# A change to a kernel

A Trainium2 kernel in Tile. Each change is traced through the code before it is run; then its result is given, and at the end why.

## The inputs

From the reference program:

~~~python
D_MODEL = 1024
BATCH = 1
SEQ = 1024
DEPTH = 1
DEC_BATCH = 8
DEC_SEQ = 1
PAST_LEN = 8192
PAGE_SIZE = 128
R_HEADS = 8
R_HEAD_DIM = 64
R_WIDTH = R_HEADS * R_HEAD_DIM
W_LORA = 64
A_LORA = 64
G_LORA = 128
R_GN_EPS = 64e-5
M_HEADS = 4
M_HEAD_DIM = 128
M_WIDTH = M_HEADS * M_HEAD_DIM
CONV_W = 4
MLSTM_CHUNK = 64
M_GN_EPS = 1e-5
D_FF = 4 * D_MODEL
RMS_EPS = 1e-6
R_SHIFT_COLS = 3 * R_WIDTH + W_LORA + A_LORA + G_LORA
M_COLS = 3 * M_WIDTH + 2 * M_HEADS
GATE_COLS = 2 * D_MODEL
IN_COLS = R_SHIFT_COLS + M_COLS + GATE_COLS
F32 = jnp.float32
kernel_name = 'rwkv7_mlstm_gated_hybrid_step'
_first_inputs = setup_inputs
_narrow_inputs = setup_inputs
~~~

The reference program's inputs, by name, type and shape:

~~~text
x_prompt: float32 [1, 1024, 1024]
x_sample: float32 [8, 1, 1024]
state_rwkv_shift: float32 [1, 8, 1024]
state_rwkv_wkv: float32 [1, 8, 8, 64, 64]
state_mlstm_C: float32 [1, 8, 4, 128, 128]
state_mlstm_n: float32 [1, 8, 4, 128]
state_mlstm_m: float32 [1, 8, 4]
state_mlstm_conv: float32 [1, 8, 3, 512]
norm_mix_g: float32 [1, 1024]
w_in: float32 [1, 1024, 5384]
r_mu: float32 [1, 1792]
r_w0: float32 [1, 512]
r_w2: float32 [1, 64, 512]
r_a0: float32 [1, 512]
r_a2: float32 [1, 64, 512]
r_g2: float32 [1, 128, 512]
r_kk: float32 [1, 512]
r_ka: float32 [1, 512]
r_rk: float32 [1, 8, 64]
r_gn_w: float32 [1, 512]
r_gn_b: float32 [1, 512]
r_up: float32 [1, 512, 1024]
m_conv_w: float32 [1, 4, 512]
m_conv_b: float32 [1, 512]
m_wq: float32 [1, 4, 128, 128]
m_wk: float32 [1, 4, 128, 128]
m_i_b: float32 [1, 4]
m_f_b: float32 [1, 4]
m_gn_w: float32 [1, 512]
m_skip: float32 [1, 512]
m_up: float32 [1, 512, 1024]
gate_b: float32 [1, 2048]
w_out: float32 [1, 1024, 1024]
norm_ffn_g: float32 [1, 1024]
ffn_w1: float32 [1, 1024, 4096]
ffn_w2: float32 [1, 4096, 1024]
norm_final_g: float32 [1024]
~~~

## The kernel

This version passes the check below. Parts that the changes do not touch are left out, as marked.

~~~python
import math
from contextlib import ExitStack
import concourse.bass as bass
import concourse.tile as tile
from concourse import mybir
from concourse._compat import with_exitstack
F32 = mybir.dt.float32
F32R = mybir.dt.float32r
AF = mybir.ActivationFunctionType
ALU = mybir.AluOpType
PSUM = bass.MemoryType.PSUM
DRAM = bass.MemoryType.DRAM
D = 1024
T = 1024
NS = 8
NT = T + NS
NX = NT + NS
KD = D // 128
FF = 4 * D
RH, RD = 8, 64
MH, MD = 4, 128
C = 64
NB = 4
BT = NB * C
GN = 344
GROUPS = [(0, 344), (344, 688), (688, 1032)]
RGROUPS = [(0, 344), (344, 688), (688, 1040)]
KAPPA = math.exp(-0.5)
RMS_EPS = 1e-6
R_GN_EPS = 64e-5
M_GN_EPS = 1e-5
PCOLS = {}
_off = 0
for _n, _w in [("mu", 14), ("w0", 4), ("a0", 4), ("kk", 4), ("ka", 4), ("rk", 4), ("gnw", 4), ("gnb", 4),
               ("cw", 16), ("cb", 4), ("mgnw", 4), ("mskip", 4), ("gateb", 16), ("g1", 8), ("g2", 8), ("g3", 8),
               ("ib", 1), ("fb", 1)]:
    PCOLS[_n] = _off
    _off += _w
NPAR = _off
CCOLS = {}
_off = 0
for _n, _w in [("id", 128), ("mG", 128), ("l2", 64), ("l4", 64), ("l8", 64), ("l16", 64), ("l32", 64), ("m1", 64),
               ("i64", 64), ("ones64", 128), ("ones", 128), ("cm", 128), ("rst", BT)]:
    CCOLS[_n] = _off
    _off += _w
NCON = _off
def host_consts():
    import numpy as np
    c = np.zeros((128, NCON), np.float32)
    def put(name, a):
        c[: a.shape[0], CCOLS[name] : CCOLS[name] + a.shape[1]] = a
    p = np.arange(128)
    s = p % 64
    t = np.arange(64)
    put("id", np.eye(128))
    put("mG", np.concatenate([t[None] > s[:, None], t[None] >= s[:, None]], 1))
    for m in (2, 4, 8, 16, 32):
        put(f"l{m}", (s[:, None] // (2 * m) == t[None] // (2 * m)) & (s[:, None] // m == t[None] // m + 1))
    put("m1", (s[:, None] % 2 == 0) & (t[None] == s[:, None] + 1))
    put("i64", s[:, None] == t[None])
    put("ones64", p[:, None] // 64 == p[None] // 64)
    put("ones", np.ones((128, 128)))
    put("cm", np.where(p[None] >= p[:, None], 0.0, -1e30))
    r = np.ones((128, BT))
    r[:, ::C] = 0
    put("rst", r)
    return c
@with_exitstack
def hybrid_step(ctx: ExitStack, tc: tile.TileContext, I: dict, O: dict):
    nc = tc.nc
    V, S, G, PE = nc.vector, nc.scalar, nc.gpsimd, nc.tensor
    dma = nc.sync.dma_start
    cp = ctx.enter_context(tc.tile_pool(name="cp", bufs=1))
    xp = ctx.enter_context(tc.tile_pool(name="xp", bufs=1))
    wp = ctx.enter_context(tc.tile_pool(name="wp", bufs=2))
    gp = ctx.enter_context(tc.tile_pool(name="gp", bufs=6))
    ps = ctx.enter_context(tc.tile_pool(name="ps", bufs=1, space=PSUM))
    dp = ctx.enter_context(tc.tile_pool(name="dp", bufs=1, space=DRAM))
    con = cp.tile([128, NCON], F32, name="con")
    par = cp.tile([128, NPAR], F32, name="par")
    bias = cp.tile([128, 8], F32, name="bias")
    par2 = cp.tile([128, 18], F32, name="par2")
    xo = cp.tile([128, KD, 9], F32, name="xo")
    d_gate = dp.tile([16, 128, NT], F32, name="d_gate")
    d_yr = dp.tile([4, 128, NT], F32, name="d_yr")
    d_sp = dp.tile([6, NS, 512], F32, name="d_sp")
    d_sy = dp.tile([NS, 512], F32, name="d_sy")
    def P(name, i=0, rows=slice(0, 128)):
        c0 = PCOLS[name] + i
        return par[rows, c0 : c0 + 1]
    def K(name, w, rows=slice(0, 128)):
        c0 = CCOLS[name]
        return con[rows, c0 : c0 + w]
    ident = K("id", 128)
    def mm(out, lhsT, rhs, start, stop):
        PE.matmul(out, lhsT, rhs, start=start, stop=stop)
    def tt(out, a, b, op):
        V.tensor_tensor(out, a, b, op)
    def stt(out, a, s, b, op0, op1):
        V.scalar_tensor_tensor(out, a, s, b, op0, op1)
    def act(out, in_, f, **kw):
        return S.activation(out, in_, f, **kw)
    def log_exp_set(after=None):
        if after is None:
            S.preload_act_table_set("natural_log_exp_and_others")
            return
        with tc.issue_after(after.ins):
            S.preload_act_table_set("natural_log_exp_and_others")
    MUL, ADD, SUB, MAX, MIN = ALU.mult, ALU.add, ALU.subtract, ALU.max, ALU.min
    def bank(tag, name, bufs):
        return ps.tile([128, 512], F32, name=name, tag=tag, bufs=bufs)
    def bmain():
        return bank("mm", "psm", 2)
    def bb():
        return bank("b", "psb", 3)
    def bt():
        return bank("t", "pst", 1)
    def bs():
        return bank("s", "pss", 1)
    def by():
        return bank("y", "psy", 1)
    def gst(name, dt=F32):
        return gp.tile([128, 360], dt, name=name, tag="gst")
    dma(par[:], I["par"])
    log_exp_set()
    for i, v in enumerate([RMS_EPS, R_GN_EPS, M_GN_EPS, 1.0, 10.0 * math.log(2.0)]):
        G.memset(bias[:, i : i + 1], v)
    B_RMS, B_RGN, B_MGN, B_ONE, B_KK = (bias[:, i : i + 1] for i in range(5))
    def wload(src):
        raw = wp.tile([128, KD, 128], F32, name="wraw", tag="wraw")
        dma(raw[:], src)
        return raw
    def wsplit(raw):
        hi = wp.tile([128, KD, 128], F32R, name="whi", tag="whi")
        lo = wp.tile([128, KD, 128], F32R, name="wlo", tag="wlo")
        act(hi[:], raw[:], AF.Copy)
        tt(lo[:], raw[:], hi[:].bitcast(F32), SUB)
        return hi, lo
    def mm3(pt, n, w, ks, acts, c0, first=True, last=True):
        hi, lo = w
        for i, (k, a) in enumerate(zip(ks, acts)):
            xh, xl = a
            f, l = first and i == 0, last and i == len(ks) - 1
            mm(pt[:, :n], hi[:, k, :], xh[:, c0 : c0 + n], f, False)
            mm(pt[:, :n], hi[:, k, :], xl[:, c0 : c0 + n], False, False)
            mm(pt[:, :n], lo[:, k, :], xh[:, c0 : c0 + n], False, l)
    rctx = ExitStack()
    rp = rctx.enter_context(tc.tile_pool(name="rp", bufs=1))
    def R(shape, name, tag=None, bufs=1, dt=F32):
        return rp.tile(shape, dt, name=name, tag=tag or name, bufs=bufs)
    xtags = ["v", "v", "xm", "gt", "so", "vf", "sgf", "rw1"]
    xr = []
    for k in range(KD):
        b = 2 if xtags[k] in ("v", "gt") else 1
        xr.append(R([128, NX], f"xr{k}", tag=xtags[k], bufs=b))
    for g, (c0, c1) in enumerate(RGROUPS):
        for k in range(KD):
            dma(xr[k][:, c0:c1], I["xT"][:, k, c0:c1])
        if g == 0:
            dma(con[:], I["con"])
    xa = []
    for k in range(KD):
        xh = xp.tile([128, NX], F32R, name=f"xh{k}", tag=f"x{2 * k}")
        xl = xp.tile([128, NX], F32R, name=f"xl{k}", tag=f"x{2 * k + 1}")
        xa.append((xh, xl))
    def rms_rstd(src, n, alloc):
        pt = bb()
        for k in range(KD):
            sq = alloc("sq")
            act(sq[:, :n], src(k), AF.Square)
            mm(pt[:, :n], K("ones", 128), sq[:, :n], k == 0, k == KD - 1)
        rs = alloc("rs")
        act(rs[:, :n], pt[:, :n], AF.Ln, scale=1.0 / D, bias=B_RMS)
        act(rs[:, :n], rs[:, :n], AF.Exp, scale=-0.5)
        return rs
    for g, (c0, c1) in enumerate(GROUPS):
        n = c1 - c0
        rs = rms_rstd(lambda k: xr[k][:, c0:c1], n, gst)
        for k in range(KD):
            xh, xl = xa[k]
            xt = gst("xt")
            stt(xt[:, :n], xr[k][:, c0:c1], P("g1", k), rs[:, :n], MUL, MUL)
            act(xh[:, c0:c1], xt[:, :n], AF.Copy)
            tt(xl[:, c0:c1], xt[:, :n], xh[:, c0:c1].bitcast(F32), SUB)
            if g == 2:
                G.tensor_copy(xo[:, k, :], xt[:, n - 9 : n])
                act(xh[:, NT:NX], xr[k][:, NT:NX], AF.Copy)
                tt(xl[:, NT:NX], xr[k][:, NT:NX], xh[:, NT:NX].bitcast(F32), SUB)
    dma(O["xo"], xo[:])
    V.tensor_scalar(par2[:, 0:14], par[:, PCOLS["mu"] : PCOLS["mu"] + 14], -1.0, 1.0, MUL, ADD)
    V.tensor_scalar(par2[:, 14:18], par[:, PCOLS["ka"] : PCOLS["ka"] + 4], -1.0, 1.0, MUL, ADD)
    def evac_shift(dst, ti):
        mu, omu = P("mu", ti), par2[:, ti : ti + 1]
        carry = {}
        def f(g, pt):
            c0, c1 = RGROUPS[g]
            n = min(c1, NT) - c0
            m1 = carry.pop(g, None)
            if m1 is None:
# ... lines 200 to 211 left out
    def evac_copy(dst, off=0):
        def f(g, pt):
            c0, c1 = GROUPS[g]
            act(dst[:, off + c0 : off + c1], pt[:, : c1 - c0], AF.Copy)
        return f
    def evac_gate(ti):
        def f(g, pt):
            c0, c1 = GROUPS[g]
            t = gst("gt")
            act(t[:, : c1 - c0], pt[:, : c1 - c0], AF.Identity, bias=P("gateb", ti))
            dma(d_gate[ti, :, c0:c1], t[:, : c1 - c0])
        return f
    def emit_jobs(js):
        n = len(js)
        raws, ws = {}, {}
        def load(i):
            if i < n and i not in raws:
                raws[i] = js[i]["load"]() if "load" in js[i] else wload(js[i]["src"])
        def split(i):
            if i < n and i not in ws:
                load(i)
                ws[i] = js[i]["split"](raws[i]) if "split" in js[i] else wsplit(raws[i])
        load(0)
        load(1)
        split(0)
        for i, j in enumerate(js):
            load(i + 2)
            split(i + 1)
            w = ws.pop(i)
            raws.pop(i)
            j["run"](w)
            for f in j.get("after", ()):
                f()
    def proj(src, groups, evac, after=(), **kw):
        def run(w):
            for g, (c0, c1) in enumerate(groups):
                pt = bmain()
                mm3(pt, c1 - c0, w, range(KD), xa, c0)
                evac(g, pt)
        return dict(src=src, run=run, after=list(after), **kw)
# ... lines 252 to 257 left out
    def lora_post():
        act(lw[0:64, :], lw[0:64, :], AF.Tanh)
        log_exp_set(act(sxg[:], sxg[:], AF.Sigmoid))
# ... lines 261 to 265 left out
    def rwkv_alloc(hp):
        rt[hp] = R([128, NT], "r", tag=["r", "xm"][hp % 2])
        kt_[hp] = R([128, NT], "k", tag=["k", "so"][hp % 2])
        vt_[hp] = R([128, NT], "v", bufs=2)
# ... lines 270 to 277 left out
        for c0, c1 in GROUPS:
# ... lines 279 to 288 left out
    def rwkv_front(hp, q):
# ... lines 290 to 292 left out
        cs = slice(t0, t0 + n)
        W = BT + NS
# ... lines 295 to 301 left out
        sq = R([128, W], "sqq")
# ... lines 303 to 329 left out
        V.tensor_tensor_scan(c[:], K("rst", BT), sg[:, :BT], 0.0, MUL, ADD)
# ... lines 331 to 334 left out
        act(c3, c3, AF.Exp, scale=KAPPA)
# ... lines 336 to 338 left out
        def v3(x):
            return x.rearrange("p (j t) -> p j t", j=NB)
# ... lines 341 to 361 left out
        pt = bb()
# ... lines 363 to 388 left out
        def bc(name):
            return K(name, 64).unsqueeze(1).to_broadcast([128, NB, 64])
# ... lines 391 to 423 left out
        cs = slice(t0, t0 + n)
# ... lines 425 to 500 left out
        def bk_(i):
            return sv[:, i, :].unsqueeze(1).to_broadcast([128, 8, 64])
# ... lines 503 to 524 left out
        pt = bb()
# ... lines 526 to 530 left out
        def f2(x):
            return x.rearrange("p h b -> p (h b)")
# ... lines 533 to 549 left out
    NH = 512
# ... lines 551 to 558 left out
    MA, MB = slice(0, 4), slice(32, 36)
    MC, MD_ = slice(64, 68), slice(96, 100)
    def mgate_load():
        raw = R([128, KD, 8], "wraw8")
        dma(raw[:], I["wg"])
        return raw
    def mgate_split(raw):
        hi = wp.tile([128, KD, 128], F32R, name="whi", tag="whi")
        lo = wp.tile([128, KD, 128], F32R, name="wlo", tag="wlo")
        G.memset(hi[:].bitcast(F32), 0.0)
        G.memset(lo[:].bitcast(F32), 0.0)
        for i in (0, 1):
            act(hi[:, :, 32 * i : 32 * i + 4], raw[:, :, 4 * i : 4 * i + 4], AF.Copy)
            tt(lo[:, :, 32 * i : 32 * i + 4], raw[:, :, 4 * i : 4 * i + 4], hi[:, :, 32 * i : 32 * i + 4].bitcast(F32), SUB)
        return hi, lo
    def mgate_evac(g, pt):
        c0, c1 = GROUPS[g]
        if g == 0:
            mst["rw1"] = R([128, NT], "rw1")
            mst["rows"] = R([128, T], "rows")
        act(mst["rw1"][MA, c0:c1], pt[MA, : c1 - c0], AF.Identity, bias=P("ib", 0, MA))
        act(mst["rw1"][MB, c0:c1], pt[MB, : c1 - c0], AF.Identity, bias=P("fb", 0, MB))
    def mrows():
        rw, ro = mst["rw1"], mst["rows"]
        li, lf, b, m = rw[MA], rw[MB], rw[MC], rw[MD_]
        tmp = R([128, NT], "mtmp", tag="sgf")
        ta = tmp[MB]
        act(ta, lf, AF.Abs)
        act(ta, ta, AF.Exp, scale=-1.0)
        act(ta, ta, AF.Ln, bias=B_ONE[MB])
        stt(lf, lf, 0.0, ta, MIN, SUB)
        G.memset(ro[:], 0.0)
        V.tensor_tensor_scan(m[:, 0:T], lf[:, 0:T], li[:, 0:T], 0.0, ADD, MAX)
        for j in range(8):
            cs = slice(128 * j, 128 * j + 128)
            V.tensor_tensor_scan(b[:, cs], K("ones", 128, MB), lf[:, cs], 0.0, MUL, ADD)
        tt(ro[MA], li[:, 0:T], b[:, 0:T], SUB)
        tt(ro[MD_], b[:, 0:T], m[:, 0:T], SUB)
        V.tensor_scalar_mul(ro[MC], m[:, 0:T], -1.0)
        mp = R([128, 8], "mp")
        G.memset(mp[:], 0.0)
        V.tensor_copy(mp[MD_, 1:8], m[:, 127 : T - 128 : 128])
        tt(ro[MB].rearrange("p (j t) -> p j t", j=8), ro[MD_].rearrange("p (j t) -> p j t", j=8),
           mp[MD_].unsqueeze(2).to_broadcast([4, 8, 128]), ADD)
        dma(O["pm"], m[:, T - 1 : T])
        for hf in (0, 1):
# ... lines 605 to 607 left out
            p3 = pt[:].rearrange("p (j c) -> p j c", j=4)
            js = slice(4 * hf, 4 * hf + 4)
            V.tensor_copy(gu[:, js, :], p3[:, :, 0:4])
            act(gw[:, js, :], p3[:, :, 32:36], AF.Exp)
            act(ge[:, js, :], p3[:, :, 64:68], AF.Exp)
        pt = bb()
        for h in range(4):
            mm(pt[:, 8 * h : 8 * h + 8], ident[:, 32 + h : 33 + h].to_broadcast([128, 128]), ro[:, 127::128], True, True)
        act(gg[:].rearrange("p h j -> p (h j)"), pt[:, 0:32], AF.Exp)
        sm = R([128, 4, NS], "sm")
        G.memset(sm[:], 0.0)
# ... lines 619 to 631 left out
        pt = bb()
# ... lines 633 to 637 left out
    def mlstm_alloc(h):
        xm = R([128, 3 + NT], "xm")
        so = R([128, NT], "so", tag=["so", "v"][h % 2], bufs=1 + h % 2)
        vf = R([128, NT], "vf", tag=["vf", "v"][h % 2], bufs=1 + h % 2)
        xs = R([128, 4, NS], "xcs", bufs=2)
        wqk = R([128, 2, 128], "wqk", bufs=2)
        G.memset(xm[:, 0:3], 0.0)
        dma(xs[:, 0:3, :], I["conv0"][h])
        dma(wqk[:], I["wqk"][h])
        mst[h] = dict(xm=xm, so=so, vf=vf, xs=xs, wqk=wqk)
    def mlstm_head(h):
# ... lines 649 to 661 left out
        sl = R([128, NT], "sl", tag="sgf")
# ... lines 663 to 750 left out
        pt = bs()
# ... lines 752 to 754 left out
        kk = R([128, NS], "kq")
        act(qq[:], pt[:, 0:8], AF.Copy, scale=qs)
        tt(kk[:], pt[:, 8:16], wi, MUL)
        pt = bs()
        PE.transpose(pt[0:NS, 0:128], kk[:], ident)
        PE.transpose(pt[0:NS, 128:256], vf[:, T:NT], ident)
# ... lines 761 to 773 left out
        dma(O["sn"][h], n0[:])
        nq = R([128, NS], "nq")
        tt(nq[:], n0[:], qq[:], MUL)
        pt = bs()
        for b in range(NS):
            mm(pt[:, b : b + 1], C0[:, b, :], qq[:, b : b + 1], True, True)
        mm(pt[:, 8:16], K("ones", 128), nq[:], True, True)
        hh = R([128, NS], "hh")
        h2 = R([128, NS], "h2")
        act(h2[:], pt[:, 8:16], AF.Abs)
        tt(h2[:], h2[:], em, MAX)
        V.reciprocal(h2[:], h2[:])
        tt(hh[:], pt[:, 0:8], h2[:], MUL)
        pt = bs()
        mm(pt[:, 0:8], K("ones", 128), hh[:], True, True)
        stt(hh[:], pt[:, 0:8], -1.0 / MD, hh[:], MUL, ADD)
        tt(h2[:], hh[:], hh[:], MUL)
        pt = bs()
        mm(pt[:, 0:8], K("ones", 128), h2[:], True, True)
        act(h2[:], pt[:, 0:8], AF.Ln, scale=1.0 / MD, bias=B_MGN)
        act(h2[:], h2[:], AF.Exp, scale=-0.5)
        tt(hh[:], hh[:], h2[:], MUL)
        stt(hh[:], hh[:], P("mgnw", h), sx[:, T:NT], MUL, ADD)
        tt(ym[:, T:NT], hh[:], so[:, T:NT], MUL)
    def gate(i):
        return proj(I["win"][26 + i], GROUPS, evac_gate(i))
    def rj(ti, get, after=()):
        def ev(g, pt):
            evs[ti](g, pt)
        evs = {}
        def run(w):
            evs[ti] = evac_shift(get(), ti)
            for g, (c0, c1) in enumerate(RGROUPS):
                pt = bmain()
                mm3(pt, c1 - c0, w, range(KD), xa, c0)
                evs[ti](g, pt)
        return dict(src=I["win"][ti], run=run, after=list(after))
    def mj(ti, get, off=0, after=()):
        def run(w):
            f = evac_copy(get(), off)
            for g, (c0, c1) in enumerate(GROUPS):
                pt = bmain()
                mm3(pt, c1 - c0, w, range(KD), xa, c0)
                f(g, pt)
        return dict(src=I["win"][ti], run=run, after=list(after))
    def run_gens(*gens):
        gens = list(gens)
        while gens:
            for g in list(gens):
                if next(g, gens) is gens:
                    gens.remove(g)
    def rkv(hp):
        return [rj(hp, lambda: (rwkv_alloc(hp), rt[hp])[1]), rj(4 + hp, lambda: kt_[hp]), rj(8 + hp, lambda: vt_[hp])]
    js = [rj(12, lambda: lw), rj(13, lambda: sxg, after=[lora_post])] + rkv(0)
    js.append(proj(None, GROUPS, mgate_evac, load=mgate_load, split=mgate_split, after=[mrows]))
    gi = 0
    blocks = [(hp, q) for hp in range(4) for q in range(4)]
    def step(i):
        def f():
            if i < len(blocks) and blocks[i][1] == 0:
                rwkv_pre(blocks[i][0])
            gens = []
            if i < len(blocks):
                gens.append(rwkv_front(*blocks[i]))
            if i > 0:
                gens.append(rwkv_back(*blocks[i - 1]))
            run_gens(*gens)
        return f
# ... lines 842 to 851 left out
    for h in range(4):
        js.append(mj(14 + h, lambda h=h: (mlstm_alloc(h), mst[h]["xm"])[1], 3))
        if h == 0:
            js[-1]["after"].append(lambda: next(smp))
        js.append(mj(22 + h, lambda h=h: mst[h]["so"]))
        js.append(mj(18 + h, lambda h=h: mst[h]["vf"], after=[lambda h=h: mlstm_head(h)]))
        if h == 0:
            js[-1]["after"].append(lambda: next(smp, None))
    while gi < 16:
        js.append(gate(gi))
        gi += 1
    emit_jobs(js)
    ya = []
    for k in range(8):
        if k < 4:
            src = R([128, NT], "yr", tag="v", bufs=2)
            dma(src[:], d_yr[k])
        else:
            src = ymt[k - 4]
        yh = xp.tile([128, NX], F32R, name=f"yh{k}", tag=f"x{2 * k}")
        yl = xp.tile([128, NX], F32R, name=f"yl{k}", tag=f"x{2 * k + 1}")
        for c0, c1 in GROUPS:
            act(yh[:, c0:c1], src[:, c0:c1], AF.Copy)
            tt(yl[:, c0:c1], src[:, c0:c1], yh[:, c0:c1].bitcast(F32), SUB)
        ya.append((yh, yl))
    rctx.close()
    lp = ctx.enter_context(tc.tile_pool(name="lp", bufs=1))
    cnt = [0]
    def bl():
        cnt[0] += 1
        return bank("mm", "psm", 2) if cnt[0] % 5 < 2 else bank("b", "psb", 3)
    xres = [lp.tile([128, NT], F32, name=f"xres{k}") for k in range(KD)]
    for k in range(KD):
        dma(xres[k][:], I["xT"][:, k, 0:NT])
    ha = [(lp.tile([128, NT], F32R, name=f"hh{k}", tag=f"h{2 * k}"), lp.tile([128, NT], F32R, name=f"hl{k}", tag=f"h{2 * k + 1}"))
          for k in range(KD)]
    def up_run(m):
        def run(w):
            for g, (c0, c1) in enumerate(GROUPS):
                n = c1 - c0
                gs = []
                for i in (0, 1):
                    t = gst("gl")
                    dma(t[:, :n], d_gate[8 * i + m, :, c0:c1])
                    act(t[:, :n], t[:, :n], AF.Sigmoid)
                    gs.append(t)
                for i in (0, 1):
                    pt = bl()
                    mm3(pt, n, w, range(4 * i, 4 * i + 4), ya[4 * i : 4 * i + 4], c0)
                    tt(gs[i][:, :n], pt[:, :n], gs[i][:, :n], MUL)
                a, b = gs
                tt(a[:, :n], a[:, :n], b[:, :n], ADD)
                hh, hl = ha[m]
                act(hh[:, c0:c1], a[:, :n], AF.Copy)
                tt(hl[:, c0:c1], a[:, :n], hh[:, c0:c1].bitcast(F32), SUB)
        return run
    accs = {}
    def add_sq(m, g):
        c0, c1 = GROUPS[g]
        n = c1 - c0
        if m == 0:
            accs[g] = lp.tile([128, GN], F32, name=f"acc{g}", tag=f"acc{g}")
            act(accs[g][:, :n], xres[m][:, c0:c1], AF.Square)
        else:
            sq = gst("sq2")
            act(sq[:, :n], xres[m][:, c0:c1], AF.Square)
            tt(accs[g][:, :n], accs[g][:, :n], sq[:, :n], ADD)
    def rstd_of(g):
        c0, c1 = GROUPS[g]
        n = c1 - c0
        pt = bs()
        mm(pt[:, :n], K("ones", 128), accs[g][:, :n], True, True)
        rs = accs[g]
        act(rs[:, :n], pt[:, :n], AF.Ln, scale=1.0 / D, bias=B_RMS)
        act(rs[:, :n], rs[:, :n], AF.Exp, scale=-0.5)
        return rs
    def res_run(m, acts, last):
        def run(w):
            for g, (c0, c1) in enumerate(GROUPS):
                n = c1 - c0
                pt = bl()
                mm3(pt, n, w, range(8), acts, c0)
                tt(xres[m][:, c0:c1], xres[m][:, c0:c1], pt[:, :n], ADD)
                if last:
                    add_sq(m, g)
        return run
    hn = []
    def norm2():
        for k in range(KD):
            hn.append((xp.tile([128, NX], F32R, name=f"nh{k}", tag=f"x{2 * k}"), xp.tile([128, NX], F32R, name=f"nl{k}", tag=f"x{2 * k + 1}")))
        for g, (c0, c1) in enumerate(GROUPS):
            n = c1 - c0
            rs = rstd_of(g)
            for k in range(KD):
                t = gst("xt2")
                stt(t[:, :n], xres[k][:, c0:c1], P("g2", k), rs[:, :n], MUL, MUL)
                act(hn[k][0][:, c0:c1], t[:, :n], AF.Copy)
                tt(hn[k][1][:, c0:c1], t[:, :n], hn[k][0][:, c0:c1].bitcast(F32), SUB)
    def ffn1_run(hid, m):
        def run(w):
            hid[m] = (lp.tile([128, NT], F32R, name=f"fh{m}", tag=f"h{2 * m}"), lp.tile([128, NT], F32R, name=f"fl{m}", tag=f"h{2 * m + 1}"))
            for g, (c0, c1) in enumerate(GROUPS):
                n = c1 - c0
                pt = bl()
                mm3(pt, n, w, range(8), hn, c0)
                r, s = gst("rl"), gst("s2")
                act(r[:, :n], pt[:, :n], AF.Relu)
                act(hid[m][0][:, c0:c1], r[:, :n], AF.Square)
                tt(s[:, :n], r[:, :n], r[:, :n], MUL)
                tt(hid[m][1][:, c0:c1], s[:, :n], hid[m][0][:, c0:c1].bitcast(F32), SUB)
        return run
    js = [dict(src=I["wup"][m], run=up_run(m)) for m in range(8)]
    js += [dict(src=I["wout"][m], run=res_run(m, ha, True)) for m in range(8)]
    js[-1]["after"] = [norm2]
    for b in range(4):
        hid = [None] * 8
        js += [dict(src=I["w1"][8 * b + m], run=ffn1_run(hid, m)) for m in range(8)]
        js += [dict(src=I["w2"][b, m], run=res_run(m, hid, b == 3)) for m in range(8)]
    emit_jobs(js)
    for g, (c0, c1) in enumerate(GROUPS):
        n = c1 - c0
        rs = rstd_of(g)
        for k in range(KD):
            t = gst("yo")
            stt(t[:, :n], xres[k][:, c0:c1], P("g3", k), rs[:, :n], MUL, MUL)
            dma(O["yT"][k, :, c0:c1], t[:, :n])
_IN = ["xT", "par", "con", "win", "wg", "lora", "rg2", "wqk", "wup", "wout", "w1", "w2", "s_wkv", "C0", "n0", "m0", "conv0"]
_OUT = {"yT": (8, 128, NT), "xo": (128, 8, 9), "pwkv": (4, 128, 64), "swkv": (64, 64, 64), "pC": (4, 128, 128), "pn": (4, 128, 1),
        "pm": (4, 1), "pconv": (4, 128, 3), "sC": (4, 128, 8, 128), "sn": (4, 128, 8), "sm": (4, 8), "sconv": (4, 128, 3, 8)}
def lay_out(inp):
    import numpy as np
    f = {k: np.asarray(v, np.float32) for k, v in inp.items()}
    w = {k: v[0] for k, v in f.items() if k not in ("x_prompt", "x_sample", "norm_final_g")}
    x = np.concatenate([f["x_prompt"][0], f["x_sample"][:, 0], w["state_rwkv_shift"]], 0)
    out = {"xT": x.T.reshape(KD, 128, NX).transpose(1, 0, 2)}
    par = np.zeros((128, NPAR), np.float32)
    def put(name, a):
        a = a.reshape(-1, 128).T
        par[:, PCOLS[name] : PCOLS[name] + a.shape[1]] = a
    for name, src in [("mu", "r_mu"), ("w0", "r_w0"), ("a0", "r_a0"), ("kk", "r_kk"), ("ka", "r_ka"), ("rk", "r_rk"), ("gnw", "r_gn_w"),
                      ("gnb", "r_gn_b"), ("cw", "m_conv_w"), ("cb", "m_conv_b"), ("mgnw", "m_gn_w"), ("mskip", "m_skip"),
                      ("gateb", "gate_b"), ("g1", "norm_mix_g"), ("g2", "norm_ffn_g")]:
        put(name, w[src])
    put("g3", f["norm_final_g"])
    par[0:4, PCOLS["ib"]] = w["m_i_b"]
    par[32:36, PCOLS["fb"]] = w["m_f_b"]
    out["par"] = par
    out["con"] = host_consts()
    def tiles(a):
        k, c = a.shape
        return a.reshape(k // 128, 128, c // 128, 128).transpose(2, 1, 0, 3)
    wi = w["w_in"]
    out["win"] = tiles(np.concatenate([wi[:, :3328], wi[:, 3336:]], 1))
    out["wg"] = wi[:, 3328:3336].reshape(KD, 128, 8).transpose(1, 0, 2)
    out["lora"] = np.concatenate([w["r_w2"], w["r_a2"]], 0).reshape(128, 4, 128).transpose(1, 0, 2)
    out["rg2"] = w["r_g2"].reshape(128, 4, 128).transpose(1, 0, 2)
    out["wqk"] = np.stack([w["m_wq"], w["m_wk"]], 2)
    out["wup"] = tiles(np.concatenate([w["r_up"], w["m_up"]], 0))
    out["wout"] = tiles(w["w_out"])
    out["w1"] = tiles(w["ffn_w1"])
    out["w2"] = w["ffn_w2"].reshape(4, 8, 128, 8, 128).transpose(0, 3, 2, 1, 4)
    out["s_wkv"] = w["state_rwkv_wkv"].reshape(64, 64, 64)
    out["C0"] = w["state_mlstm_C"].transpose(1, 2, 0, 3)
    out["n0"] = w["state_mlstm_n"].transpose(1, 2, 0)
    out["m0"] = w["state_mlstm_m"].T
    out["conv0"] = w["state_mlstm_conv"].reshape(NS, 3, 4, 128).transpose(2, 3, 1, 0)
    return {k: np.ascontiguousarray(out[k]) for k in _IN}
def gather(r):
    import numpy as np
    y = r["yT"].reshape(D, NT).T
    xo = r["xo"].transpose(2, 1, 0).reshape(9, D)
    got = (
        y[:T].reshape(1, T, D),
        y[T:].reshape(NS, 1, D),
        xo[0].reshape(1, 1, D),
        r["pwkv"].reshape(1, 1, 8, 64, 64).transpose(0, 1, 2, 4, 3),
        r["pC"].reshape(1, 1, 4, 128, 128),
        r["pn"].reshape(1, 1, 4, 128),
        r["pm"].reshape(1, 1, 4),
        r["pconv"].reshape(512, 3).T.reshape(1, 1, 3, 512),
        xo[1:].reshape(1, NS, D),
        r["swkv"].reshape(1, 8, 8, 64, 64),
        r["sC"].transpose(2, 0, 1, 3).reshape(1, 8, 4, 128, 128),
        r["sn"].transpose(2, 0, 1).reshape(1, 8, 4, 128),
        r["sm"].T.reshape(1, 8, 4),
        r["sconv"].transpose(3, 2, 0, 1).reshape(1, 8, 3, 512),
    )
    return tuple(np.ascontiguousarray(a) for a in got)
def kernel(**inputs):
    import concourse.bacc as _bacc
    from concourse.bass_utils import run_bass_kernel_spmd as _run
    nc = _bacc.Bacc("TRN2", target_bir_lowering=False, num_devices=1)
    arrays = lay_out(inputs)
    I = {k: nc.dram_tensor(f"in_{k}", a.shape, F32, kind="ExternalInput").ap() for k, a in arrays.items()}
    O = {k: nc.dram_tensor(f"out_{k}", s, F32, kind="ExternalOutput").ap() for k, s in _OUT.items()}
    with tile.TileContext(nc) as tc:
        hybrid_step(tc, I, O)
    r = _run(nc, [{f"in_{k}": a for k, a in arrays.items()}], core_ids=[0]).results[0]
    return gather({k: r[f"out_{k}"] for k in _OUT})
~~~

## The check

Each version is built for the chip and then run in the instruction-level simulator with its race detector on. The run must end, and the outputs must be finite and agree with the reference within bounds. A version can fail by a data race, a semaphore race, a deadlock, NaN or inf, wrong values, a read of memory that it has not written, or a refusal by the build. The simulator fills memory that was never written with NaN and refuses most reads of bytes that still belong to an earlier tile. Tile gives a tile its slot at its first write; tiles of one tag take their slots in the order in which the code first writes them, while other ready work may be reordered; a deadlock over slots is found when the kernel is built.

## Change 1, to the kernel above

~~~diff
--- before.py
+++ after.py
@@ -40,7 +40,7 @@
 CCOLS = {}
 _off = 0
 for _n, _w in [("id", 128), ("mG", 128), ("l2", 64), ("l4", 64), ("l8", 64), ("l16", 64), ("l32", 64), ("m1", 64),
-               ("i64", 64), ("ones64", 128), ("ones", 128), ("cm", 128), ("rst", BT)]:
+               ("i64", 64), ("ones64", 128), ("cm", 128), ("rst", BT)]:
     CCOLS[_n] = _off
     _off += _w
 NCON = _off
@@ -59,7 +59,6 @@
     put("m1", (s[:, None] % 2 == 0) & (t[None] == s[:, None] + 1))
     put("i64", s[:, None] == t[None])
     put("ones64", p[:, None] // 64 == p[None] // 64)
-    put("ones", np.ones((128, 128)))
     put("cm", np.where(p[None] >= p[:, None], 0.0, -1e30))
     r = np.ones((128, BT))
     r[:, ::C] = 0
@@ -73,10 +72,13 @@
     cp = ctx.enter_context(tc.tile_pool(name="cp", bufs=1))
     xp = ctx.enter_context(tc.tile_pool(name="xp", bufs=1))
     wp = ctx.enter_context(tc.tile_pool(name="wp", bufs=2))
-    gp = ctx.enter_context(tc.tile_pool(name="gp", bufs=6))
-    ps = ctx.enter_context(tc.tile_pool(name="ps", bufs=1, space=PSUM))
     dp = ctx.enter_context(tc.tile_pool(name="dp", bufs=1, space=DRAM))
-    con = cp.tile([128, NCON], F32, name="con")
+    rctx = ExitStack()
+    gp = rctx.enter_context(tc.tile_pool(name="gp", bufs=6))
+    ps = rctx.enter_context(tc.tile_pool(name="ps", bufs=1, space=PSUM))
+    rp = rctx.enter_context(tc.tile_pool(name="rp", bufs=1))
+    con = rp.tile([128, NCON], F32, name="con")
+    ones = cp.tile([128, 128], F32, name="ones")
     par = cp.tile([128, NPAR], F32, name="par")
     bias = cp.tile([128, 8], F32, name="bias")
     par2 = cp.tile([128, 18], F32, name="par2")
@@ -122,6 +124,7 @@
     def gst(name, dt=F32):
         return gp.tile([128, 360], dt, name=name, tag="gst")
     dma(par[:], I["par"])
+    G.memset(ones[:], 1.0)
     log_exp_set()
     for i, v in enumerate([RMS_EPS, R_GN_EPS, M_GN_EPS, 1.0, 10.0 * math.log(2.0)]):
         G.memset(bias[:, i : i + 1], v)
@@ -144,8 +147,6 @@
             mm(pt[:, :n], hi[:, k, :], xh[:, c0 : c0 + n], f, False)
             mm(pt[:, :n], hi[:, k, :], xl[:, c0 : c0 + n], False, False)
             mm(pt[:, :n], lo[:, k, :], xh[:, c0 : c0 + n], False, l)
-    rctx = ExitStack()
-    rp = rctx.enter_context(tc.tile_pool(name="rp", bufs=1))
     def R(shape, name, tag=None, bufs=1, dt=F32):
         return rp.tile(shape, dt, name=name, tag=tag or name, bufs=bufs)
     xtags = ["v", "v", "xm", "gt", "so", "vf", "sgf", "rw1"]
@@ -168,7 +169,7 @@
         for k in range(KD):
             sq = alloc("sq")
             act(sq[:, :n], src(k), AF.Square)
-            mm(pt[:, :n], K("ones", 128), sq[:, :n], k == 0, k == KD - 1)
+            mm(pt[:, :n], ones[:], sq[:, :n], k == 0, k == KD - 1)
         rs = alloc("rs")
         act(rs[:, :n], pt[:, :n], AF.Ln, scale=1.0 / D, bias=B_RMS)
         act(rs[:, :n], rs[:, :n], AF.Exp, scale=-0.5)
@@ -591,7 +592,7 @@
         V.tensor_tensor_scan(m[:, 0:T], lf[:, 0:T], li[:, 0:T], 0.0, ADD, MAX)
         for j in range(8):
             cs = slice(128 * j, 128 * j + 128)
-            V.tensor_tensor_scan(b[:, cs], K("ones", 128, MB), lf[:, cs], 0.0, MUL, ADD)
+            V.tensor_tensor_scan(b[:, cs], ones[MB], lf[:, cs], 0.0, MUL, ADD)
         tt(ro[MA], li[:, 0:T], b[:, 0:T], SUB)
         tt(ro[MD_], b[:, 0:T], m[:, 0:T], SUB)
         V.tensor_scalar_mul(ro[MC], m[:, 0:T], -1.0)
@@ -777,7 +778,7 @@
         pt = bs()
         for b in range(NS):
             mm(pt[:, b : b + 1], C0[:, b, :], qq[:, b : b + 1], True, True)
-        mm(pt[:, 8:16], K("ones", 128), nq[:], True, True)
+        mm(pt[:, 8:16], ones[:], nq[:], True, True)
         hh = R([128, NS], "hh")
         h2 = R([128, NS], "h2")
         act(h2[:], pt[:, 8:16], AF.Abs)
@@ -785,11 +786,11 @@
         V.reciprocal(h2[:], h2[:])
         tt(hh[:], pt[:, 0:8], h2[:], MUL)
         pt = bs()
-        mm(pt[:, 0:8], K("ones", 128), hh[:], True, True)
+        mm(pt[:, 0:8], ones[:], hh[:], True, True)
         stt(hh[:], pt[:, 0:8], -1.0 / MD, hh[:], MUL, ADD)
         tt(h2[:], hh[:], hh[:], MUL)
         pt = bs()
-        mm(pt[:, 0:8], K("ones", 128), h2[:], True, True)
+        mm(pt[:, 0:8], ones[:], h2[:], True, True)
         act(h2[:], pt[:, 0:8], AF.Ln, scale=1.0 / MD, bias=B_MGN)
         act(h2[:], h2[:], AF.Exp, scale=-0.5)
         tt(hh[:], hh[:], h2[:], MUL)
@@ -875,106 +876,294 @@
             tt(yl[:, c0:c1], src[:, c0:c1], yh[:, c0:c1].bitcast(F32), SUB)
         ya.append((yh, yl))
     rctx.close()
+    HT, QT = NT // 2, NT // 4
     lp = ctx.enter_context(tc.tile_pool(name="lp", bufs=1))
-    cnt = [0]
-    def bl():
-        cnt[0] += 1
-        return bank("mm", "psm", 2) if cnt[0] % 5 < 2 else bank("b", "psb", 3)
-    xres = [lp.tile([128, NT], F32, name=f"xres{k}") for k in range(KD)]
-    for k in range(KD):
-        dma(xres[k][:], I["xT"][:, k, 0:NT])
-    ha = [(lp.tile([128, NT], F32R, name=f"hh{k}", tag=f"h{2 * k}"), lp.tile([128, NT], F32R, name=f"hl{k}", tag=f"h{2 * k + 1}"))
-          for k in range(KD)]
+    pl = ctx.enter_context(tc.tile_pool(name="pl", bufs=1, space=PSUM))
+    def slot(name, tag, shape=(128, 2, 2, QT), dt=F32R):
+        return (xp if tag[0] == "x" else lp).tile(list(shape), dt, name=name, tag=tag)
+    def tmp(name):
+        return lp.tile([128, 2, QT], F32, name=name, tag="t", bufs=4)
+    def bank2():
+        return pl.tile([128, 2, 512], F32, name="bank", tag="bank", bufs=4)[:, :, 0:QT]
+    def flat(a):
+        return a.rearrange("p a b -> p (a b)")
+    xres = [lp.tile([128, 2, 2, QT], F32, name=f"xres{k}") for k in range(KD)]
+    ha = [[slot(f"ha{k}{i}", f"h{2 * k + i}") for i in (0, 1)] for k in range(KD)]
+    acc = lp.tile([128, 2, 2, QT], F32, name="acc")
+    def mmq(pt, ss, wh, wl, xh, xl, first, last):
+        for i, (w, x) in enumerate(((wh, xh), (wl, xh), (wh, xl))):
+            for s in ss:
+                mm(pt[:, s], w, x(s), first and i == 0, last and i == 2)
     def up_run(m):
         def run(w):
-            for g, (c0, c1) in enumerate(GROUPS):
-                n = c1 - c0
+            wh, wl = w
+            for h in (0, 1):
                 gs = []
                 for i in (0, 1):
-                    t = gst("gl")
-                    dma(t[:, :n], d_gate[8 * i + m, :, c0:c1])
-                    act(t[:, :n], t[:, :n], AF.Sigmoid)
+                    t = tmp("gl")
+                    dma(flat(t[:]), d_gate[8 * i + m, :, HT * h : HT * h + HT])
+                    act(t[:], t[:], AF.Sigmoid)
                     gs.append(t)
                 for i in (0, 1):
-                    pt = bl()
-                    mm3(pt, n, w, range(4 * i, 4 * i + 4), ya[4 * i : 4 * i + 4], c0)
-                    tt(gs[i][:, :n], pt[:, :n], gs[i][:, :n], MUL)
+                    pt = bank2()
+                    for k in range(4 * i, 4 * i + 4):
+                        xh, xl = [lambda s, a=a: a[:, HT * h + QT * s : HT * h + QT * s + QT] for a in ya[k]]
+                        mmq(pt, (0, 1), wh[:, k, :], wl[:, k, :], xh, xl, k % 4 == 0, k % 4 == 3)
+                    tt(gs[i][:], pt, gs[i][:], MUL)
                 a, b = gs
-                tt(a[:, :n], a[:, :n], b[:, :n], ADD)
+                tt(a[:], a[:], b[:], ADD)
                 hh, hl = ha[m]
-                act(hh[:, c0:c1], a[:, :n], AF.Copy)
-                tt(hl[:, c0:c1], a[:, :n], hh[:, c0:c1].bitcast(F32), SUB)
+                act(hh[:, :, h], a[:], AF.Copy)
+                tt(hl[:, :, h], a[:], hh[:, :, h].bitcast(F32), SUB)
         return run
-    accs = {}
-    def add_sq(m, g):
-        c0, c1 = GROUPS[g]
-        n = c1 - c0
+    def add_sq(sq, m, s):
         if m == 0:
-            accs[g] = lp.tile([128, GN], F32, name=f"acc{g}", tag=f"acc{g}")
-            act(accs[g][:, :n], xres[m][:, c0:c1], AF.Square)
+            act(acc[:, s], xres[m][:, :, s], AF.Square)
         else:
-            sq = gst("sq2")
-            act(sq[:, :n], xres[m][:, c0:c1], AF.Square)
-            tt(accs[g][:, :n], accs[g][:, :n], sq[:, :n], ADD)
-    def rstd_of(g):
-        c0, c1 = GROUPS[g]
-        n = c1 - c0
-        pt = bs()
-        mm(pt[:, :n], K("ones", 128), accs[g][:, :n], True, True)
-        rs = accs[g]
-        act(rs[:, :n], pt[:, :n], AF.Ln, scale=1.0 / D, bias=B_RMS)
-        act(rs[:, :n], rs[:, :n], AF.Exp, scale=-0.5)
+            act(sq, xres[m][:, :, s], AF.Square)
+            tt(acc[:, s], acc[:, s], sq, ADD)
+    def rstd_of(s):
+        pt = bank2()
+        for h in (0, 1):
+            mm(pt[:, h], ones[:], acc[:, s, h], True, True)
+        rs = acc[:, s]
+        act(rs, pt, AF.Ln, scale=1.0 / D, bias=B_RMS)
+        act(rs, rs, AF.Exp, scale=-0.5)
         return rs
-    def res_run(m, acts, last):
+    def out_run(m, s):
         def run(w):
-            for g, (c0, c1) in enumerate(GROUPS):
-                n = c1 - c0
-                pt = bl()
-                mm3(pt, n, w, range(8), acts, c0)
-                tt(xres[m][:, c0:c1], xres[m][:, c0:c1], pt[:, :n], ADD)
-                if last:
-                    add_sq(m, g)
+            wh, wl = w
+            pt = bank2()
+            for k in range(KD):
+                xh, xl = [lambda h, a=a: a[:, s, h] for a in ha[k]]
+                mmq(pt, (0, 1), wh[:, k, :], wl[:, k, :], xh, xl, k == 0, k == KD - 1)
+            tt(xres[m][:, :, s], xres[m][:, :, s], pt, ADD)
+            add_sq(tmp("sq")[:], m, s)
         return run
-    hn = []
-    def norm2():
+    NP = 7
+    cmb = {}
+    def comb_slots():
+        for c in range(4):
+            for k in range(4):
+                cmb[c, k] = slot(f"cmb{c}{k}", f"x{4 * c + k}")
+        for c in range(4, NP):
+            for k in range(4):
+                i = 4 * (c - 4) + k
+                cmb[c, k] = ha[i // 2][i % 2]
+    def raw_of(c, k, s):
+        return cmb[c, k][:, s, 1].bitcast(F32)
+    def hi_lo(c, k, s, src):
+        t = cmb[c, k]
+        act(t[:, s, 0], src, AF.Copy)
+        tt(t[:, s, 1], src, t[:, s, 0].bitcast(F32), SUB)
+    def norm2(s):
+        rs = rstd_of(s)
+        def hn(c, k, kt, h):
+            stt(raw_of(c, k, s), xres[kt][:, h, s], P("g2", kt), rs[:, h], MUL, MUL)
+        for k in range(4):
+            yield
+            hn(0, k, k, 0)
+            hn(3, k, k, 1)
+            G.tensor_tensor(raw_of(2, k, s), raw_of(3, k, s), raw_of(0, k, s), SUB)
+            hi_lo(0, k, s, raw_of(0, k, s))
+        for k in range(4):
+            yield
+            hn(6, k, k + 4, 1)
+            G.tensor_tensor(raw_of(5, k, s), raw_of(6, k, s), raw_of(2, k, s), SUB)
+            hi_lo(1, k, s, raw_of(5, k, s))
+        yield
+        for k in range(4):
+            hi_lo(2, k, s, raw_of(2, k, s))
+        yield
+        for k in range(4):
+            G.tensor_tensor(raw_of(3, k, s), raw_of(6, k, s), raw_of(3, k, s), SUB)
+            hi_lo(3, k, s, raw_of(3, k, s))
+        for k in range(4):
+            yield
+            hn(4, k, k + 4, 0)
+            G.tensor_tensor(raw_of(5, k, s), raw_of(4, k, s), raw_of(5, k, s), SUB)
+            hi_lo(4, k, s, raw_of(4, k, s))
+        yield
+        for k in range(4):
+            hi_lo(5, k, s, raw_of(5, k, s))
+            hi_lo(6, k, s, raw_of(6, k, s))
+    nw = [0]
+    def wtile(src, at=None):
+        if at is None:
+            t = wp.tile([128, 2, 4, 128], F32R, name="wc", tag=("whi", "wlo")[nw[0] % 2])
+            nw[0] += 1
+            at = t[:, 0], t[:, 1]
+        hi, lo = at
+        if src.shape[2] != 128:
+            hi, lo = [x.rearrange("p (k m) c -> p k (m c)", k=2) for x in at]
+        act(hi, src, AF.Copy)
+        tt(lo, src, hi.bitcast(F32), SUB)
+        return at
+    raws = {}
+    def load1(i):
+        if i < 16:
+            for j in (0, 1):
+                raws[i, j] = wp.tile([128, KD, 128], F32, name="wraw", tag="wraw")
+                dma(raws[i, j][:], I["w1"][2 * i + j])
+    def load2(i):
+        raws[i] = slot("w2r", "w2r", [128, 2, D], F32)
+        dma(raws[i][:], I["w2"][i])
+    def split1(i, p, at=None):
+        ra, rb = raws[i, 0], raws[i, 1]
+        a11, a12, a21, a22 = ra[:, 0:4], ra[:, 4:8], rb[:, 0:4], rb[:, 4:8]
+        if p == 1:
+            tt(a21, a21, a22, ADD)
+            tt(a11, a21, a11, SUB)
+        elif p == 3:
+            tt(a21, a22, a11, SUB)
+        elif p == 6:
+            tt(a12, a12, a11, SUB)
+        return wtile((a11, a11, a21, a21, a12, a22, a12)[p], at)
+    def split2(i, g):
+        return wtile(raws[i][:, :, 256 * g : 256 * g + 256])
+    hid = [[slot(f"hid{m}{j}", f"h{12 + 2 * m + j}") for j in (0, 1)] for m in (0, 1)]
+    def hidden(c, m, h):
+        act(c, c, AF.Relu)
+        act(c, c, AF.Square)
+        act(hid[m][0][:, h], c, AF.Copy)
+        tt(hid[m][1][:, h], c, hid[m][0][:, h].bitcast(F32), SUB)
+    cst = {}
+    def ffn1_step(i, p, t, ss=(0, 1)):
+        pt = bank2()
+        for k in range(4):
+            xh, xl = [lambda s, j=j: cmb[p, k][:, s, j] for j in (0, 1)]
+            mmq(pt, ss, t[0][:, k], t[1][:, k], xh, xl, k == 0, k == 3)
+        sl = slice(ss[0], ss[-1] + 1)
+        done = ss[-1] == 1
+        def new(key):
+            if (i, key) not in cst:
+                cst[i, key] = tmp(key)
+            return cst[i, key]
+        def plus(key, to=None):
+            tt(new(to or key)[:, sl], new(key)[:, sl], pt[:, sl], ADD)
+        if p == 0:
+            act(new("s1")[:, sl], pt[:, sl], AF.Copy)
+        elif p == 1:
+            plus("s1", "u2")
+        elif p == 2:
+            plus("u2", "u4")
+        elif p == 3:
+            plus("u2")
+            plus("u4", "c22")
+        elif p == 4:
+            plus("s1")
+        elif p == 5:
+            plus("u2")
+        else:
+            plus("u4")
+        if p >= 3 and done:
+            hidden(*{3: (new("c22")[:], 1, 1), 4: (new("s1")[:], 0, 0), 5: (new("u2")[:], 1, 0), 6: (new("u4")[:], 0, 1)}[p])
+    def ffn2_step(ms, h, t, ss=(0, 1), then=None):
+        pts = [bank2() for m in ms]
+        sl = slice(ss[0], ss[-1] + 1)
+        for k in (0, 1):
+            xh, xl = [lambda s, j=j: hid[k][j][:, h, s] for j in (0, 1)]
+            for m, pt in zip(ms, pts):
+                c = 2 * k + m % 2
+                mmq(pt, ss, t[0][:, c], t[1][:, c], xh, xl, k == 0, k == 1)
+        for m, pt in zip(ms, pts):
+            tt(xres[m][:, h, sl], xres[m][:, h, sl], pt[:, sl], ADD)
+            if then:
+                then(m)
+    js = [dict(src=I["wup"][m], run=up_run(m)) for m in range(8)]
+    js += [dict(src=I["wout"][m], run=out_run(m, s)) for s in (0, 1) for m in range(8)]
+    gen = []
+    def n2(n=1):
+        if not gen:
+            comb_slots()
+            gen.append(norm2(0))
+        for _ in range(n):
+            next(gen[0], None)
+    for k in range(KD):
+        js[k]["after"] = [lambda k=k: dma(xres[k][:].rearrange("p h s t -> p (h s t)"), I["xT"][:, k, 0:NT])]
+    for i in range(7):
+        js[16 + i]["after"] = [lambda: n2(3)]
+    wf = []
+    def first_weights():
+        t = slot("w00", "w2r", [128, 4, 4, 128])
+        wf.extend(split1(0, p, (t[:, 2 * p], t[:, 2 * p + 1])) for p in (0, 1))
+        wf.extend(split1(0, p) for p in (2, 3))
+    js[20]["after"].append(lambda: load1(0))
+    js[22]["after"].append(first_weights)
+    emit_jobs(js)
+    n2(30)
+    g1 = norm2(1)
+    next(g1)
+    next(g1)
+    wf.extend(split1(0, p) for p in (4, 5))
+    wf.append(split1(0, 6, tuple(raws[0, j][:, 0:4].bitcast(F32R) for j in (0, 1))))
+    for p in range(NP):
+        next(g1)
+        ffn1_step(0, p, wf[p], (0,))
+        next(g1, None)
+    for _ in g1:
+        pass
+    for p in range(NP):
+        ffn1_step(0, p, wf[p], (1,))
+    wts = {}
+    seq = [(i, j) for i in range(16) for j in range(11)]
+    def want(q):
+        if q < len(seq) and q not in wts:
+            i, j = seq[q]
+            if j == 0 and (i, 0) not in raws:
+                load1(i)
+            wts[q] = split1(i, j) if j < 7 else split2(i, j - 7)
+    for i in range(16):
+        load2(i)
+        for p in range(NP if i else 0):
+            q = 11 * i + p
+            for n in range(1, 4):
+                want(q + n)
+            ffn1_step(i, p, wts.pop(q))
+        load1(i + 1)
+        q = 11 * i + NP
+        if i < 15:
+            for g in (0, 2):
+                for n in range(4):
+                    want(q + g + n)
+                for h in (0, 1):
+                    for m in (2 * g, 2 * g + 2):
+                        ffn2_step((m, m + 1), h, wts[q + m // 2])
+    parts = [(0, (0, 1)), (1, (0,)), (1, (1,))]
+    def final(a, h, ss):
+        sl = slice(ss[0], ss[-1] + 1)
+        pt = bank2()
+        for s in ss:
+            mm(pt[:, s], ones[:], a[:, s], True, True)
+        act(a[:, sl], pt[:, sl], AF.Ln, scale=1.0 / D, bias=B_RMS)
+        act(a[:, sl], a[:, sl], AF.Exp, scale=-0.5)
+        c0 = HT * h + QT * ss[0]
         for k in range(KD):
-            hn.append((xp.tile([128, NX], F32R, name=f"nh{k}", tag=f"x{2 * k}"), xp.tile([128, NX], F32R, name=f"nl{k}", tag=f"x{2 * k + 1}")))
-        for g, (c0, c1) in enumerate(GROUPS):
-            n = c1 - c0
-            rs = rstd_of(g)
-            for k in range(KD):
-                t = gst("xt2")
-                stt(t[:, :n], xres[k][:, c0:c1], P("g2", k), rs[:, :n], MUL, MUL)
-                act(hn[k][0][:, c0:c1], t[:, :n], AF.Copy)
-                tt(hn[k][1][:, c0:c1], t[:, :n], hn[k][0][:, c0:c1].bitcast(F32), SUB)
-    def ffn1_run(hid, m):
-        def run(w):
-            hid[m] = (lp.tile([128, NT], F32R, name=f"fh{m}", tag=f"h{2 * m}"), lp.tile([128, NT], F32R, name=f"fl{m}", tag=f"h{2 * m + 1}"))
-            for g, (c0, c1) in enumerate(GROUPS):
-                n = c1 - c0
-                pt = bl()
-                mm3(pt, n, w, range(8), hn, c0)
-                r, s = gst("rl"), gst("s2")
-                act(r[:, :n], pt[:, :n], AF.Relu)
-                act(hid[m][0][:, c0:c1], r[:, :n], AF.Square)
-                tt(s[:, :n], r[:, :n], r[:, :n], MUL)
-                tt(hid[m][1][:, c0:c1], s[:, :n], hid[m][0][:, c0:c1].bitcast(F32), SUB)
-        return run
-    js = [dict(src=I["wup"][m], run=up_run(m)) for m in range(8)]
-    js += [dict(src=I["wout"][m], run=res_run(m, ha, True)) for m in range(8)]
-    js[-1]["after"] = [norm2]
-    for b in range(4):
-        hid = [None] * 8
-        js += [dict(src=I["w1"][8 * b + m], run=ffn1_run(hid, m)) for m in range(8)]
-        js += [dict(src=I["w2"][b, m], run=res_run(m, hid, b == 3)) for m in range(8)]
-    emit_jobs(js)
-    for g, (c0, c1) in enumerate(GROUPS):
-        n = c1 - c0
-        rs = rstd_of(g)
-        for k in range(KD):
-            t = gst("yo")
-            stt(t[:, :n], xres[k][:, c0:c1], P("g3", k), rs[:, :n], MUL, MUL)
-            dma(O["yT"][k, :, c0:c1], t[:, :n])
+            stt(xres[k][:, h, sl], xres[k][:, h, sl], P("g3", k), a[:, sl], MUL, MUL)
+            dma(O["yT"][k, :, c0 : c0 + QT * len(ss)], flat(xres[k][:, h, sl]))
+            if k % 2:
+                yield
+    gens = []
+    for i, (h, ss) in enumerate(parts):
+        sl = slice(ss[0], ss[-1] + 1)
+        na = slot("acc2", f"h{2 * i}", [128, 2, QT], F32)
+        def sq_sum(m):
+            if m == 0:
+                act(na[:, sl], xres[m][:, h, sl], AF.Square)
+            else:
+                sq = tmp("sq")
+                act(sq[:, sl], xres[m][:, h, sl], AF.Square)
+                G.tensor_tensor(na[:, sl], na[:, sl], sq[:, sl], ADD)
+        for m in (0, 2, 4, 6):
+            want(q + min(3, m // 2 + 2))
+            ffn2_step((m, m + 1), h, wts[q + m // 2], ss, sq_sum)
+            for g in gens:
+                if m > 0:
+                    next(g, None)
+        gens.append(final(na, h, ss))
+    for g in gens:
+        for _ in g:
+            pass
 _IN = ["xT", "par", "con", "win", "wg", "lora", "rg2", "wqk", "wup", "wout", "w1", "w2", "s_wkv", "C0", "n0", "m0", "conv0"]
 _OUT = {"yT": (8, 128, NT), "xo": (128, 8, 9), "pwkv": (4, 128, 64), "swkv": (64, 64, 64), "pC": (4, 128, 128), "pn": (4, 128, 1),
         "pm": (4, 1), "pconv": (4, 128, 3), "sC": (4, 128, 8, 128), "sn": (4, 128, 8), "sm": (4, 8), "sconv": (4, 128, 3, 8)}
@@ -1009,7 +1198,7 @@
     out["wup"] = tiles(np.concatenate([w["r_up"], w["m_up"]], 0))
     out["wout"] = tiles(w["w_out"])
     out["w1"] = tiles(w["ffn_w1"])
-    out["w2"] = w["ffn_w2"].reshape(4, 8, 128, 8, 128).transpose(0, 3, 2, 1, 4)
+    out["w2"] = w["ffn_w2"].reshape(16, 2, 128, D).transpose(0, 2, 1, 3)
     out["s_wkv"] = w["state_rwkv_wkv"].reshape(64, 64, 64)
     out["C0"] = w["state_mlstm_C"].transpose(1, 2, 0, 3)
     out["n0"] = w["state_mlstm_n"].transpose(1, 2, 0)
~~~

### Trace

1. The diff in order.
   - `CCOLS`, `host_consts`: the "ones" block leaves `con`, so NCON goes from 1344 to 1216.
   - Pools: `gp`, `ps`, `rp` now sit in `rctx`; `con` moves to `rp`; a new `ones` [128,128] goes in `cp`, memset by GpSimd.
   - Five shown uses of `K("ones", …)` become `ones`.
   - After `rctx.close()`: pools `lp` and `pl` (PSUM, tag "bank", 2 KiB x 2, bufs=4); tags x0..x15, h0..h15, "t" (bufs 4), "w2r".
   - Up and out jobs use quarter columns, QT = 258, HT = 516.
   - FFN1 becomes seven products per pair of hidden tiles (`norm2`, `split1`, `ffn1_step`).
   - FFN2 goes per pair (`split2`, `ffn2_step`), and `final` is interleaved.
   - Weight tiles: tags wraw, whi and wlo of `wp`, bufs=2 each. `load1` takes two wraw tiles, hooked on `js[20]`; `first_weights` on `js[22]`.
   - `w2` host layout is (16,128,2,1024).

2. `ones`: `G.memset(ones[:], 1.0)` precedes every reader in code, and `ones[MB]` is partitions 32..35, as before. `con` is read only through `K`; no `K` call is printed after `rctx.close()`. Uses in left-out lines (mlstm_head, mrows, rwkv parts) are not visible and are not judged. Closed for the printed part.

3. PSUM: each `bank` tile is [128,2,512] fp32, two banks; four of them make eight banks. The old `ps` held 2+3+1+1+1 = 8 and is closed first. `pt[:, s]` is 258 columns inside bank s, so each accumulation group has its own bank. `first and i == 0` is start for each s. Closed.

4. SBUF in phase two, with 32-byte padding:
   - xres 8 x 4128 = 33024.
   - h tags 16 x 4128 = 66048.
   - acc 4128.
   - "t" 4 x 2080 = 8320.
   - w2r 8192. This makes lp 119712.
   - xp 16 x 4160 = 66560.
   - wp 6 x 4096 = 24576.
   - cp 512+448+32+96+288 = 1376.

   The total is 212224. The Trainium skill's SBUF page gives 224 KiB less 16 KiB for descriptors, about 208 KiB. About 600 bytes remain, if no unseen tile lives in cp, xp or wp. Printed lines fit.

5. Do the seven products give the right sums? With A from `ra`, `rb` and B from normalized xres:
   - p=1: a21 = A21+A22 (S1), a11 = S1-A11 (S2).
   - p=3: a21 = A22-S2 = A11-A21.
   - p=6: a12 = A12-S2.
   - cmb0 = B11, cmb1 = T2 = B22-T1, cmb2 = T1 = B12-B11, cmb3 = B22-B12, cmb4 = B21, cmb5 = B21-T2, cmb6 = B22.
   - c22 = P(0)+P(1)+P(2)+P(3); s1 = P(0)+P(4); u2 = P(0)+P(1)+P(3)+P(5); u4 = P(0)+P(1)+P(2)+P(6).

   These are the Winograd outputs, placed at (1,1), (0,0), (1,0), (0,1). Each `raw_of` is consumed before its in-place `hi_lo`. Closed.

6. `cmb` over `ha`: c = 4..6 reuse ha[0..5]. `norm2(0)` writes `[:, 0]` while `out_run(m,1)` reads `[:, 1]`; it starts after js[16], when all s=0 jobs are emitted. `hid` takes h12..h15 after js[23] has read ha[6] and ha[7]. Closed.

7. "t" slots: a block holds s1, u2, u4, c22, exactly four. In block 0 they stay live over both passes, and no other `tmp` is created meanwhile. Closed.

8. wc tiles in the steady state: q in use plus q+1..q+3 make four, two per tag; `want(q+3)` reuses the slot of q-1, whose matmuls come earlier. The last block keeps q..q+3. Closed.

9. wraw, bufs=2, at the hand-over from `emit_jobs` to FFN1. Does the order of first writes leave a slot for each? js has 24 entries: 0..7 up, 8..15 out s=0, 16..23 out s=1. Each trip runs `load(i + 2)`, `split(i + 1)`, `run`, then the `after` list.
   - Trip 19: `load(21)`, `split(20)`.
   - Trip 20: `load(22)`, `split(21)`, run 20, then after: `n2(3)`, `load1(0)`, which makes tiles A = raws[0,0] and B = raws[0,1].
   - Trip 21: `load(23)`, `split(22)`.
   - Trip 22: `split(23)`, run 22, then `first_weights`.
   - Trip 23: run 23.

   First-write order in the tag is thus raw21, raw22, A, B, raw23.

10. Slots: raw21 and raw22 hold both. A takes raw21's after `split(21)`. B takes raw22's after `split(22)`, which needs only raw22. raw23 then needs A or B to be released. Tiles of one tag are first written in code order, so raw23 cannot go ahead of A or B.

11. When is A or B released? `split1(0, p)` reads both for p = 0..6, and p=6 puts its result into them: `tuple(raws[0, j][:, 0:4].bitcast(F32R) for j in (0, 1))`. The last readers are the matmuls of `ffn1_step(0, 6, wf[6], …)` for (0,) and (1,). So A and B both stay held until those matmuls end.

12. Do those matmuls depend on raw23? The (1,) pass reads `cmb[6, k][:, 1, …]`, written by `norm2(1)`, which begins with `rstd_of(1)` on `acc[:, 1]`. `acc[:, 1]` is completed by `add_sq(…, 7, 1)` inside `out_run(7, 1)`, which is js[23]. Its weights come from `split(23)`, which reads raw23. So raw23 waits for A or B, A and B wait for `ffn1_step(0,6)` on s=1, and that waits for js[23], hence raw23. The cycle is closed, with no timing in it.

13. Could a third slot break it? `wp` has bufs=2 and neither wraw call passes its own `bufs`. Could `load(23)` run earlier? Only `load(i + 2)` at i=21, or `split(23)` at i=22, calls it, and `js[20]["after"]` runs at the end of trip 20. Neither escapes. The same hook on a later job would not meet this order, but the code names 20.

14. Remaining places: `load1(i + 1)` follows the last `split1` of block i; `load2(i)` reuses w2r after block i-1's `split2`, or after w00's matmuls for i=0; `w2` reshaped to (16,2,128,D) and transposed matches `raws[i][:, k, col]`. `acc2` takes h0, h2, h4 after the last FFN1. No further fault in these places.

15. Ranking: the wraw cycle is certain on every schedule that keeps first-write order within a tag, and it is met when the build allocates slots, before any value is computed. The tight space sum fits in the printed lines. The forecast is a deadlock over wraw slots, found at the build.

Verdict before the run: it deadlocks (chance of passing: 4 in 100).

### Result

The version deadlocked.

~~~text
DeadlockException: Deadlock detected!
Tile w2r_12783 (needed by I-12784, InstDMACopy from kernel.py::1010) is waiting for a slot of tag 'w2r' (without tag= or offset=, a tile's tag is its name) of pool 'lp' (bufs=1); all of that tag's slots are held by w00_12396.
Tile wraw_12264 (needed by I-12265, InstDMACopy from kernel.py::134) is waiting for a slot of tag 'wraw' (without tag= or offset=, a tile's tag is its name) of pool 'wp' (bufs=2); all of that tag's slots are held by wraw_12260, wraw_12262.
If the tiles on a line above must be live at the same time, raise bufs= for their tag or give some of them another tag.
  line 1236, in kernel: with tile.TileContext(nc) as tc:
~~~

## Why change 1 failed

Another version passed the same check. Against the failing version (the hunks that bear on the fault; 8 others are left out):

~~~diff
--- before.py
+++ after.py
@@ -1076,33 +1077,39 @@
     def n2(n=1):
         if not gen:
             comb_slots()
-            gen.append(norm2(0))
+            gen.append(norm2(0, lambda i: tmp("hn")))
         for _ in range(n):
             next(gen[0], None)
     for k in range(KD):
         js[k]["after"] = [lambda k=k: dma(xres[k][:].rearrange("p h s t -> p (h s t)"), I["xT"][:, k, 0:NT])]
-    for i in range(7):
-        js[16 + i]["after"] = [lambda: n2(3)]
+    for i in range(16, 23):
+        js[i]["after"] = [lambda: n2(3)]
     wf = []
     def first_weights():
         t = slot("w00", "w2r", [128, 4, 4, 128])
         wf.extend(split1(0, p, (t[:, 2 * p], t[:, 2 * p + 1])) for p in (0, 1))
         wf.extend(split1(0, p) for p in (2, 3))
-    js[20]["after"].append(lambda: load1(0))
+    js[21]["after"].append(lambda: load1(0))
     js[22]["after"].append(first_weights)
     emit_jobs(js)
     n2(30)
-    g1 = norm2(1)
-    next(g1)
-    next(g1)
+    for p in range(3):
+        ffn1_step(0, p, wf[p], (0,))
+    hr = [slot("hraw", f"h{12 + i}", dt=F32) for i in range(4)]
+    g1 = norm2(1, lambda i: hr[i // 2][:, i % 2])
+    for _ in range(5):
+        next(g1)
     wf.extend(split1(0, p) for p in (4, 5))
-    wf.append(split1(0, 6, tuple(raws[0, j][:, 0:4].bitcast(F32R) for j in (0, 1))))
-    for p in range(NP):
+    for p in range(3, NP):
         next(g1)
+        if p == 4:
+            t = slot("w06", "acc", [128, 2, 4, 128])
+            wf.append(split1(0, 6, (t[:, 0], t[:, 1])))
         ffn1_step(0, p, wf[p], (0,))
-        next(g1, None)
+        next(g1)
     for _ in g1:
         pass
+    hid.extend([slot(f"hid{m}{j}", f"h{12 + 2 * m + j}") for j in (0, 1)] for m in (0, 1))
     for p in range(NP):
         ffn1_step(0, p, wf[p], (1,))
     wts = {}
~~~

The message names a slot cycle on tag `wraw`, which has two slots. `js[20]["after"].append(lambda: load1(0))` runs at the end of trip 20, after `load(22)`. The weights of the last out job, raw 23, are loaded only by `load(i + 2)` on trip 21. The first-write order is therefore raw21, raw22, the two tiles of `load1(0)`, raw23. By the settled rule that tiles of one tag are first written in code order, the two `load1(0)` tiles take both slots, and raw23's DMA waits. The blocked `wraw_12264` is written from `kernel.py::134`, and `wraw_12260` and `wraw_12262` hold the slots; that these are raw23 and the `load1(0)` pair is likely from the adjacent ids.

Neither holder can be released. `split1(0, 6)` stores into them, and its readers include the `(1,)` pass, which needs `norm2(1)`, hence `out_run(7, 1)`, hence raw23. A shorter loop closes too: `split(23)` precedes `first_weights` in the order of `whi` and `wlo`, so `split1(0, 2)` cannot get a slot before raw23 is split.

The `w2r` line is a consequence: `w00` waits for readers in the same `(1,)` pass.

The repair's `js[21]["after"].append(lambda: load1(0))` puts `load(23)` first, a real cure. `w06` also stops product 6 from holding the pair; alone it would leave the shorter loop (not run).

On a chip. The build stops while the instructions are being ordered, so no program exists and nothing reaches a chip.

The trace in hindsight. The forecast was right. No step's conclusion is found false by this run. Step 11 is loose where it says that `split1(0, p)` reads both for p = 0..6: products 0 and 4 read only `raws[0, 0]` and products 2 and 5 only `raws[0, 1]`, but both tiles are still held as it says, since product 6 stores into both. Steps 9 to 12 decided it: the trip-by-trip order raw21, raw22, A, B, raw23, then the chain from A and B through `ffn1_step(0, 6, …)` on s=1 back to raw23. Step 13's remark that a later job would not meet this order agrees with the repair's `js[21]`. The trace did not foresee the `w2r` line, which follows from the same block. Steps 2 and 4 set left-out lines aside. The result settles the cycle; the product algebra was not tested by this run.

To carry over. When a prefetch for the next phase shares a tag with a loader that runs ahead by a fixed distance, write out the first-write order by trips. Check that no tile of the old phase comes after the new holders while their release depends on it.
